# Decoder layer with causal convolution, multiscale pooling and squared-ReLU feed-forward

A Trainium2 kernel in Tile, and a series of changes to it. Each change is traced through the code, then its result is given.

The kernel keeps 256 prompt and 32 sample positions as 288 columns of `xT` and runs every large product as `gemm` calls into PSUM banks from the pools `acc`, `cvp` and `msp`. Each weight block and each activation is split into a high and a low F32R part, and three part products are accumulated in fp32. The sync queue brings in nearly all the weights, ScalarE, VectorE and GpSimd split them and do the elementwise work, and the row factors of the RMS norms are applied after the products as broadcast rows. Convolution and pooling run on `u_all` and `z_all`, which also carry the histories and become the state outputs. Data dependencies tracked per tile order the engines, slot releases order the reuse of buffers, and `issue_after` edges only shape the order on one engine.

## The reference

~~~python
import jax, jax.numpy as jnp
from jax import lax
import numpy as np
D_MODEL = 2048
BATCH = 1
SEQ = 256
DEPTH = 1
DEC_BATCH = 8
DEC_SEQ = 4
PAST_LEN = 2048
PAGE_SIZE = 128
D_MIX = D_MODEL
D_CONV = D_MIX // 2
N_CONV_HEADS = 4
D_POOL = D_MIX - D_CONV
N_POOL_GROUPS = 4
POOL_GROUP_W = D_POOL // N_POOL_GROUPS
POOL_WINDOWS = (2, 4, 8, 16)
POOL_MAX = 16
CONV_W = 31
D_FF = 4 * D_MODEL
D_IN = 2 * D_CONV + D_POOL
EPS = 1e-6
kernel_name = "hymba_style_conformer_conv_multiscale_pool_decoder_step"
def rmsnorm(x, g):
    xf = x.astype(jnp.float32)
    y = xf * lax.rsqrt(jnp.mean(xf * xf, axis=-1, keepdims=True) + EPS)
    return (y * g.astype(jnp.float32)).astype(x.dtype)
def layernorm(x, g, b):
    xf = x.astype(jnp.float32)
    mu = jnp.mean(xf, axis=-1, keepdims=True)
    var = jnp.mean(jnp.square(xf - mu), axis=-1, keepdims=True)
    y = (xf - mu) * lax.rsqrt(var + EPS)
    return (y * g.astype(jnp.float32) + b.astype(jnp.float32)).astype(x.dtype)
def depthwise_causal_conv(u_ext, w, b):
    c = u_ext.shape[-1]
    y = lax.conv_general_dilated(
        u_ext, w[:, None, :].astype(u_ext.dtype), window_strides=(1,), padding="VALID",
        dimension_numbers=("NWC", "WIO", "NWC"), feature_group_count=c)
    return y + b
def multiscale_pool(z_ext, pos0):
    bsz, L, _ = z_ext.shape
    H = POOL_MAX - 1
    T = L - H
    zf = z_ext.astype(jnp.float32).reshape(bsz, L, N_POOL_GROUPS, POOL_GROUP_W)
    cs = jnp.concatenate([jnp.zeros_like(zf[:, :1]), jnp.cumsum(zf, axis=1)], axis=1)
    win = jnp.array(POOL_WINDOWS, dtype=jnp.int32)
    hi = H + 1 + jnp.arange(T, dtype=jnp.int32)
    lo = hi[:, None] - win[None, :]
    g_idx = jnp.arange(N_POOL_GROUPS)[None, :]
    s = cs[:, hi] - cs[:, lo, g_idx]
    pos = pos0 + jnp.arange(T, dtype=jnp.int32)
    cnt = jnp.minimum(win[None, :], pos[:, None] + 1).astype(jnp.float32)
    d = s / cnt[None, :, :, None] - zf[:, H:]
    return d.astype(z_ext.dtype)
def trunk_layer(x, hist_conv, hist_pool, pos0, norm1_g, w_in, b_in, conv_w, conv_b,
                ln_g, ln_b, pool_w, pool_scale, w_out, norm2_g, w_ff1, w_ff2):
    bsz, T, _ = x.shape
    h = rmsnorm(x, norm1_g)
    proj = jnp.einsum("btd,de->bte", h, w_in) + b_in
    a, gate, z = proj[..., :D_CONV], proj[..., D_CONV:2 * D_CONV], proj[..., 2 * D_CONV:]
    u = a * jax.nn.sigmoid(gate)
    u_ext = jnp.concatenate([hist_conv.astype(u.dtype), u], axis=1)
    c = jax.nn.silu(layernorm(depthwise_causal_conv(u_ext, conv_w, conv_b), ln_g, ln_b))
    z_ext = jnp.concatenate([hist_pool.astype(z.dtype), z], axis=1)
    d = multiscale_pool(z_ext, pos0)
    p = jnp.einsum("btgc,gce->btge", d, pool_w).reshape(bsz, T, D_POOL) * pool_scale
    mix = jnp.concatenate([c, p], axis=-1)
    x = x + jnp.einsum("btm,md->btd", mix, w_out)
    h2 = rmsnorm(x, norm2_g)
    f = jnp.square(jax.nn.relu(jnp.einsum("btd,df->btf", h2, w_ff1)))
    x = x + jnp.einsum("btf,fd->btd", f, w_ff2)
    return x, u_ext[:, -(CONV_W - 1):], z_ext[:, -(POOL_MAX - 1):]
def setup_inputs(seed: int = 0) -> dict:
    key = jax.random.key(seed)
    ks = jax.random.split(key, 20)
    n = jax.random.normal
    f32 = jnp.float32
    return {
        "x_prompt": n(ks[0], (BATCH, SEQ, D_MODEL), f32),
        "x_sample": n(ks[1], (DEC_BATCH, DEC_SEQ, D_MODEL), f32),
        "state_conv": 0.5 * n(ks[2], (DEPTH, DEC_BATCH, CONV_W - 1, D_CONV), f32),
        "state_pool": n(ks[3], (DEPTH, DEC_BATCH, POOL_MAX - 1, D_POOL), f32),
        "norm1_g": 1.0 + 0.02 * n(ks[4], (DEPTH, D_MODEL), f32),
        "w_in": n(ks[5], (DEPTH, D_MODEL, D_IN), f32) * D_MODEL ** -0.5,
        "b_in": 0.02 * n(ks[6], (DEPTH, D_IN), f32),
        "conv_w": n(ks[7], (DEPTH, CONV_W, D_CONV), f32) * CONV_W ** -0.5,
        "conv_b": 0.02 * n(ks[8], (DEPTH, D_CONV), f32),
        "ln_g": 1.0 + 0.02 * n(ks[9], (DEPTH, D_CONV), f32),
        "ln_b": 0.02 * n(ks[10], (DEPTH, D_CONV), f32),
        "pool_w": n(ks[11], (DEPTH, N_POOL_GROUPS, POOL_GROUP_W, POOL_GROUP_W), f32) * POOL_GROUP_W ** -0.5,
        "pool_scale": 1.0 + 0.1 * n(ks[12], (DEPTH, D_POOL), f32),
        "w_out": n(ks[13], (DEPTH, D_MIX, D_MODEL), f32) * D_MIX ** -0.5,
        "norm2_g": 1.0 + 0.02 * n(ks[14], (DEPTH, D_MODEL), f32),
        "w_ff1": n(ks[15], (DEPTH, D_MODEL, D_FF), f32) * D_MODEL ** -0.5,
        "w_ff2": n(ks[16], (DEPTH, D_FF, D_MODEL), f32) * D_FF ** -0.5,
        "norm_f": 1.0 + 0.02 * n(ks[17], (D_MODEL,), f32),
    }
def reference(x_prompt, x_sample, state_conv, state_pool, norm1_g, w_in, b_in, conv_w, conv_b,
              ln_g, ln_b, pool_w, pool_scale, w_out, norm2_g, w_ff1, w_ff2, norm_f):
    xp, xs = x_prompt, x_sample
    conv_p, pool_p, conv_s, pool_s = [], [], [], []
    zc = jnp.zeros((BATCH, CONV_W - 1, D_CONV), x_prompt.dtype)
    zp = jnp.zeros((BATCH, POOL_MAX - 1, D_POOL), x_prompt.dtype)
    for l in range(DEPTH):
        params = (norm1_g[l], w_in[l], b_in[l], conv_w[l], conv_b[l], ln_g[l], ln_b[l],
                  pool_w[l], pool_scale[l], w_out[l], norm2_g[l], w_ff1[l], w_ff2[l])
        xp, cp, pp = trunk_layer(xp, zc, zp, 0, *params)
        xs, cs_, ps_ = trunk_layer(xs, state_conv[l], state_pool[l], PAST_LEN, *params)
        conv_p.append(cp); pool_p.append(pp); conv_s.append(cs_); pool_s.append(ps_)
    y_prompt = rmsnorm(xp, norm_f)
    y_sample = rmsnorm(xs, norm_f)
    new_conv_prompt = jnp.stack(conv_p, axis=0)
    new_pool_prompt = jnp.stack(pool_p, axis=0)
    new_conv_sample = jnp.stack(conv_s, axis=0)
    new_pool_sample = jnp.stack(pool_s, axis=0)
    return (y_prompt, y_sample, new_conv_prompt, new_pool_prompt, new_conv_sample, new_pool_sample)
_drawn_inputs = setup_inputs
def setup_inputs(seed=0):
    import zlib
    import numpy as np
    out = dict(_drawn_inputs(seed))
    spreads = {}
    factors = {'conv_b': 3.792, 'ln_g': 6.448, 'ln_b': 7.948, 'norm2_g': 3.435, 'norm_f': 2.812}
    for name, (base, spread) in spreads.items():
        noise = np.random.default_rng([zlib.crc32(name.encode()), seed]).standard_normal(out[name].shape)
        drawn = base * np.exp(spread * noise) if base else spread * noise
        out[name] = __import__('jax').numpy.asarray(drawn.astype(out[name].dtype))
    for name, factor in factors.items():
        out[name] = (out[name] * factor).astype(out[name].dtype)
    return out
~~~

## The kernel

This version passes the check below.

~~~python
import itertools
from contextlib import ExitStack, contextmanager, nullcontext
import concourse.bass as bass
import concourse.tile as tile
from concourse import mybir
from concourse._compat import with_exitstack
from concourse.masks import make_identity
F32 = mybir.dt.float32
F32R = mybir.dt.float32r
AF = mybir.ActivationFunctionType
ALU = mybir.AluOpType
AX = mybir.AxisListType
PSUM = bass.MemoryType.PSUM
P = 128
D = 2048
SEQ = 256
NB, NS = 8, 4
T = SEQ + NB * NS
TB = T // 3
DC = DP = 1024
DFF = 8192
CW = 31
CH = CW - 1
PH = 15
POOL_MAX = 16
EPS = 1e-6
KT = D // P
N8 = DC // P
WINDOWS = (2, 4, 8, 16)
FCH = 2048
US = CH + NS
UO = CH + SEQ
UL = UO + NB * US
ZS = PH + NS
ZO = PH + SEQ
ZL = ZO + NB * ZS
LATER = 1000000
GROUPS = (3, 2, 1, 0)
SEQUENCE = [(_s[0], int(_s[1])) for _s in "c0 c1 c2 c3 c4 p3 c5 p2 P3 c6 p1 P2 p0 P1 c7 P0".split()]
def weight_blocks():
    yield "pool_w", 0, (0, P)
    for kind, i in SEQUENCE:
        if kind != "P":
            cols = (i * P, DC + i * P) if kind == "c" else (2 * DC + 2 * i * P, 2 * DC + (2 * i + 1) * P)
            for r in range(0, D, 1024):
                yield "w_in", r, cols
    for r in (DC, 0):
        for c in range(0, D, 256):
            yield "w_out", r, (c, c + P)
    for ch in range(0, DFF, FCH):
        for c in range(ch, ch + FCH, 256):
            for r in range(0, D, 1024):
                yield "w_ff1", r, (c, c + P)
        for c in range(0, D, 256):
            for r in range(ch, ch + FCH, 1024):
                yield "w_ff2", r, (c, c + P)
TURN = "110100" * 4 + "01" * 6 + "1100" * 3
WAYS = {"c2": "GVGV", "c3": "GDGG", "c4": "GDGD", "p3": "GDDG", "c5": "GDGD", "c": "GGGV", "p": "GVVG", "w0": "VV", "w": "GG", "ff": "VV"}
VEC = (("norm1_g", 16), ("b_in", 24), ("conv_b", 8), ("ln_g", 8), ("ln_b", 8), ("pool_scale", 8), ("norm2_g", 16), ("norm_f", 16))
OFF, NV = {}, 0
for _k, _n in VEC:
    OFF[_k] = NV
    NV += _n
NG = VEC[0][1]
CWO = NV
NV += N8 * CW
@with_exitstack
def trunk_kernel(ctx: ExitStack, tc: tile.TileContext, io):
    nc = tc.nc
    const = ctx.enter_context(tc.tile_pool(name="const", bufs=1))
    rowp = ctx.enter_context(tc.tile_pool(name="rowp", bufs=2))
    wraw = ctx.enter_context(tc.tile_pool(name="wraw", bufs=6))
    wspl = ctx.enter_context(tc.tile_pool(name="wspl", bufs=5))
    actp = ctx.enter_context(tc.tile_pool(name="actp", bufs=8))
    tmpp = ctx.enter_context(tc.tile_pool(name="tmpp", bufs=8))
    prdp = ctx.enter_context(tc.tile_pool(name="prdp", bufs=2))
    acc = ctx.enter_context(tc.tile_pool(name="acc", bufs=2, space=PSUM))
    cvp = ctx.enter_context(tc.tile_pool(name="cvp", bufs=2, space=PSUM))
    msp = ctx.enter_context(tc.tile_pool(name="msp", bufs=1, space=PSUM))
    seen = {}
    def nm(s):
        seen[s] = seen.get(s, 0) + 1
        return f"{s}{seen[s]}"
    @contextmanager
    def later(by=LATER):
        tc.cur_priority += by
        yield
        tc.cur_priority -= by
    def row(name):
        return rowp.tile([P, T], F32, name=nm(name), tag="row")
    def rows(t):
        return t[:, 1:3, :], t[:, 0:4:3, :]
    def act2(name, **kw):
        return rows(actp.tile([P, 4, T], F32R, name=nm(name), **(kw or {"tag": "act"})))
    def tmp(name, n=T, tag="tmp", bufs=2):
        return tmpp.tile([P, n], F32, name=nm(name), tag=tag, bufs=bufs)
    def ms(name):
        return msp.tile([P, 2, 512], F32, name=nm(name), tag="ms")
    def f32(t):
        return t.bitcast(F32)
    def both(r):
        return r[:, None, :T].to_broadcast([P, 2, T])
    def windows(ap, n):
        (step, parts), (far, groups), (near, size) = ap.ap
        return bass.AP(ap.tensor, ap.offset, [[step, parts], [far, groups], [near, size - n + 1], [near, n]])
    def samples(ap, n):
        return ap.rearrange("p (b t) -> p b t", t=n)
    vec = const.tile([P, NV], F32, name="vec")
    xT = const.tile([P, KT, T], F32, name="xT")
    u_all = const.tile([P, N8, UL], F32, name="u_all")
    zp = ctx.enter_context(tc.tile_pool(name="zp", bufs=1))
    z_all = zp.tile([P, N8, ZL], F32, name="z_all", tag="z")
    def v(key, j):
        return vec[:, OFF[key] + j : OFF[key] + j + 1]
    def raw_tile():
        return wraw.tile([P, 4, 256], F32, name=nm("wr"), tag="wr")
    blocks = iter(range(5, io["w"].shape[0]))
    def load():
        src, raw = io["w"][next(blocks)], []
        for h in range(2):
            raw.append((raw_tile(), src[:, 4 * h : 4 * h + 4, :]))
            nc.sync.dma_start(*raw[-1])
        return raw
    def load_pool(g):
        raw, src = raw_tile(), io["w"][0]
        nc.sync.dma_start(raw[:, 0:2, :], src[:, 2 * g : 2 * g + 2, :])
        return raw
    raws = []
    def by_pair(t):
        return t[:].rearrange("p (i k) c -> p i k c", i=2)
    def first_weights(k, queue, blocks):
        src = io["w"][1 + k // 8 : 4 + k // 8 : 2].rearrange("b p k c -> p b k c")
        queue.dma_start(raws[k // 2][:, blocks], src[:, blocks, k % 8 : k % 8 + 2, :])
    def first_load(k):
        raws.append(by_pair(raw_tile()))
        nc.sync.dma_start(xT[:, k : k + 2, :], io["xT"][:, k : k + 2, :])
        if k:
            first_weights(k, nc.sync, slice(0, 2))
        else:
            first_weights(k, nc.scalar, slice(0, 1))
            first_weights(k, nc.sync, slice(1, 2))
    nc.sync.dma_start(vec[:, 0:NG], io["vec"][:, 0:NG])
    for k in range(0, 12, 2):
        first_load(k)
    ones = const.tile([P, P], F32, name="ones")
    nc.vector.memset(ones, 1.0 / DC)
    few = const.tile([P, 1], F32, name="few")
    def load_table(func, src):
        return nc.scalar.activation(few[: src.shape[0], :], src, func, bias=ones[: src.shape[0], 0:1], scale=0.0)
    load_table(AF.Abs_reciprocal_sqrt, ones[:, 0:1])
    warm = ms("warm")
    for j in range(13):
        nc.tensor.matmul(warm[:, 0, 0:P], ones, ones, start=True, stop=True)
    ident = const.tile([TB, TB], F32, name="ident", padded_shape=[TB, TB + 40])
    make_identity(nc, ident)
    rcnt = const.tile([P, 2 * POOL_MAX - 3], F32, name="rcnt")
    for w in WINDOWS:
        for t in range(w - 1):
            nc.gpsimd.memset(rcnt[:, w - 2 + t : w - 1 + t], w / (t + 1))
    nc.gpsimd.memset(u_all[:, :, 0:CH], 0.0)
    means = const.tile([P, P], F32R, name="means")
    nc.vector.tensor_scalar(means, ones, DC / D, None, op0=ALU.mult)
    means_c = const.tile([P, P], F32R, name="means_c")
    nc.gpsimd.tensor_scalar(means_c, ones, 1.0, None, op0=ALU.mult)
    cst = const.tile([P, 48], F32, name="cst")
    eps, mean_d = cst[:, 0:1], cst[:, 1:2]
    nc.vector.memset(eps, EPS)
    nc.vector.memset(mean_d, 1.0 / D)
    def inverse_root(mean, y, t, out, after=None):
        nc.scalar.activation(y, mean, AF.Abs_reciprocal_sqrt, bias=eps[: y.shape[0], :])
        if after is not None:
            load_table(after, y[:, 0:1])
        nc.vector.scalar_tensor_tensor(out=t, in0=mean, scalar=EPS, in1=y, op0=ALU.add, op1=ALU.mult)
        nc.vector.scalar_tensor_tensor(out=t, in0=t, scalar=-0.5, in1=y, op0=ALU.mult, op1=ALU.mult)
        nc.vector.scalar_tensor_tensor(out=out, in0=t, scalar=1.5, in1=y, op0=ALU.add, op1=ALU.mult)
    def rsqrt_sums(parts, column, after=None):
        pq = ms("pt")
        pt = pq[:TB, 0, 0:3]
        for n, t in enumerate(parts):
            for j in range(3):
                last = mm(pt[:, j : j + 1], t[:, j * TB : (j + 1) * TB], column, start=n + j == 0, stop=n == len(parts) - 1 and j == 2)
        st = const.tile([TB, 9], F32, name=nm("st"))
        s = [st[:, 3 * j : 3 * j + 3] for j in range(3)]
        inverse_root(pt, *s, after=after)
        return s[2], pq[:, 1, :T], last
    def spread(sums):
        s, pr, _ = sums
        for j in range(3):
            last = mm(pr[:, j * TB : (j + 1) * TB], s[:, j : j + 1].to_broadcast([TB, P]), ident, start=j == 0, stop=j == 2)
        return pr, last
    turns = {}
    def split_part(raw, src, hi, lo, way):
        nc.scalar.copy(hi, raw)
        if way == "D":
            nc.scalar.activation(lo, f32(hi), AF.Copy, scale=-1.0)
            nc.gpsimd.dma_start(lo, src, accum_op=ALU.add)
        elif way == "V":
            nc.vector.tensor_tensor(lo, raw, f32(hi), op=ALU.subtract)
        else:
            for j in range(0, raw.shape[1], 2):
                nc.gpsimd.tensor_tensor(lo[:, j : j + 2, :], raw[:, j : j + 2, :], f32(hi[:, j : j + 2, :]), op=ALU.subtract)
    def spl():
        return [wspl.tile([P, 4, 256], F32R, name=nm("w" + part), tag="w" + part) for part in ("hi", "lo")]
    def columns(hi, lo, k, m):
        return hi[:, k, m * P : (m + 1) * P], lo[:, k, m * P : (m + 1) * P]
    def split(halves, stage="ff"):
        parts = []
        for raw, src in halves:
            turns[stage] = turns.get(stage, -1) + 1
            parts.append(spl())
            ways = WAYS.get(stage) or WAYS[stage[0]]
            split_part(raw, src, *parts[-1], ways[turns[stage] % len(ways)])
        return lambda k, m: columns(*parts[k // 4], k % 4, m)
    chain = []
    def mm(*args, **kw):
        with tc.issue_after(chain[-1]) if chain else nullcontext():
            last = nc.tensor.matmul(*args, **kw)
        if chain:
            chain[0] = last.ins
        return last
    def gemm(banks, rhs, m_outer=False, between={}, classes="", by_part=False):
        n = len(rhs)
        gets = ready.pop(0)
        todo, begins = [], {}
        if by_part:
            for k in range(0, n, 2):
                sets = [range(len(banks))] if k else [range(2), range(2, len(banks))]
                for last, ms_ in enumerate(sets, 1 - len(sets)):
                    for part, (w, x) in enumerate(((0, 0), (1, 0), (0, 1))):
                        if last == 0:
                            begins[len(todo)] = (k, None, k + 1)[part]
                        todo += [(k + (1 - d if x else d), m, w, x) for m in ms_ for d in range(2)]
        else:
            pairs = [(k, m) for k in range(0, n, 2) for m in range(len(banks))]
            if m_outer:
                pairs.sort(key=lambda km: km[1])
            for k, m in pairs:
                if m == 0:
                    begins[len(todo)] = k
                todo += [(k + d, m, w, x) for d, w, x in ((0, 0, 0), (1, 0, 0), (0, 1, 0), (1, 1, 0), (1, 0, 1), (0, 0, 1))]
        head = todo[: len(classes)]
        for j, c in enumerate(classes):
            todo[j] = next(p for p in head if (p[0] + p[3]) % 2 == int(c))
            head.remove(todo[j])
        ends = {m: [f(j for j, p in enumerate(todo) if p[1] == m) for f in (min, max)] for m in range(len(banks))}
        ahead = None
        for j, (k, m, w, x) in enumerate(todo):
            if begins.get(j) in between:
                ahead = between[begins[j]]()
            with tc.issue_after(ahead.ins) if ahead is not None and not chain else nullcontext():
                last = mm(banks[m][:, :T], gets[k // 8](k % 8, m)[w], rhs[k][x], start=j == ends[m][0], stop=j == ends[m][1])
        ready.extend(itertools.islice(weights, 1))
        return last.ins
    def bank2():
        return acc.tile([P, 2, 512], F32, name=nm("ac"), tag="ac")
    def each(bk):
        return [bk[:, m, :] for m in range(2)]
    def halves(x2):
        return [(x2[0][:, m, :], x2[1][:, m, :]) for m in range(2)]
    hx, firsts = [], []
    def first_split(k0):
        firsts.append([by_pair(t) for t in spl()])
        raw, hi, lo = raws[k0 // 2], *firsts[k0 // 2]
        blocks = [slice(i, i + 1) for i in range(2)] if k0 < 4 else [slice(0, 2)]
        hx.extend(halves(act2("hx")))
        nc.scalar.copy(hi[:, blocks[0]], raw[:, blocks[0]])
        for k in range(k0, k0 + 2):
            if k == 0:
                first = nc.vector.tensor_scalar(hx[k][0], xT[:, k, :], v("norm1_g", k), None, op0=ALU.mult)
            else:
                nc.scalar.activation(hx[k][0], xT[:, k, :], AF.Copy, scale=v("norm1_g", k))
        for b in blocks[1:]:
            nc.scalar.copy(hi[:, b], raw[:, b])
        for b in blocks:
            with tc.issue_after(first.ins) if k0 == 0 else nullcontext():
                nc.vector.tensor_tensor(lo[:, b], raw[:, b], f32(hi[:, b]), op=ALU.subtract)
        for k in (k0 + 1, k0):
            hh, hl = hx[k]
            nc.vector.scalar_tensor_tensor(out=hl, in0=xT[:, k, :], scalar=v("norm1_g", k), in1=f32(hh), op0=ALU.mult, op1=ALU.subtract)
    for k in range(0, KT, 2):
        if k >= 12:
            first_load(k)
        first_split(k)
    nc.sync.dma_start(vec[:, NG:NV], io["vec"][:, NG:NV])
    korder = [2 * g + m for g in GROUPS for m in range(2)]
    def pool_weights(g):
        raw, (hi, lo) = load_pool(g), spl()
        split_part(raw[:, 0:2, :], None, hi[:, 0:2, :], lo[:, 0:2, :], "V")
        return lambda k, m: columns(hi, lo, k, m)
    def weight_groups():
        yield [lambda k, m, h=h: [t[:, m // 2, k % 2, m % 2 * P : (m % 2 + 1) * P] for t in firsts[4 * h + k // 2]] for h in range(2)]
        for kind, i in SEQUENCE[2:]:
            yield [pool_weights(i)] if kind == "P" else [split(load(), f"{kind}{i}") for _ in range(2)]
        for j in range(8):
            get = split(load(), f"w{j}")
            yield [lambda k, m, get=get: get(korder[k], m)]
        for _ in range(8):
            yield [split(load())]
        for _ in range(2 * DFF // 256):
            yield [split(load()) for _ in range(2)]
    weights = weight_groups()
    ready = [next(weights)]
    scratch = z_all[:].rearrange("p k t -> p (k t)")[:, 0 : 5 * 2 * T].rearrange("p (n k t) -> p n k t", n=5, t=T)
    tot = [scratch[:, 0], scratch[:, 1]]
    def squares():
        nc.scalar.copy(scratch[:, :, :, 0:1], f32(firsts[2][0])[:, 1, 1, 0:10].rearrange("p (n k t) -> p n k t", n=5, t=1))
        for q in range(8):
            xq = xT[:, 2 * q : 2 * q + 2, :]
            a = q // 4
            dst = scratch[:, 2 + q % 3] if q % 4 else tot[a]
            nc.scalar.activation(dst, xq, AF.Square)
            if q % 4:
                nc.vector.tensor_tensor(tot[a], tot[a], dst, op=ALU.add)
        nc.vector.tensor_tensor(tot[0], tot[0], tot[1], op=ALU.add)
        nc.vector.tensor_tensor(tot[0][:, 0, :], tot[0][:, 0, :], tot[0][:, 1, :], op=ALU.add)
        return [tot[0][:, 0, :]]
    rb = row("rb")
    cs, pcs = [], []
    sum_c = tmpp.tile([P, 2, T], F32, name="sum_c", tag="ag2", bufs=2)
    def history(i):
        nc.sync.dma_start(u_all[:, i, UO:UL], io["hist_c"][:, i, :])
    def conv_products(i, **kw):
        history(i)
        banks = each(bank2())
        gemm(banks, hx, **kw)
        return banks
    def conv_pair(i, banks):
        up = u_all[:, i, 0:UO]
        us = samples(u_all[:, i, UO:UL], US)
        ta, gate = [b[:, :T] for b in banks]
        for b in (gate, ta):
            nc.vector.tensor_tensor(b, b, rb, op=ALU.mult)
        tg = tmpp.tile([P, 2, T], F32, name=nm("tg"), tag="ag", bufs=2)[:, 0, :]
        nc.scalar.activation(tg, gate, AF.Sigmoid, bias=v("b_in", 8 + i))
        for out, a, b in ((up[:, CH:UO], ta[:, :SEQ], tg[:, :SEQ]), (us[:, :, CH:US], samples(ta[:, SEQ:T], NS), samples(tg[:, SEQ:T], NS))):
            nc.vector.scalar_tensor_tensor(out=out, in0=a, scalar=v("b_in", i), in1=b, op0=ALU.add, op1=ALU.mult)
        if i % 2 == 0:
            cs.append(actp.tile([P, 2, T], F32, name=nm("c"), tag="c", bufs=4))
        c = cs[i // 2][:, i % 2, :]
        with later():
            if i % 2 == 0:
                pcs.append(cvp.tile([P, 2, SEQ], F32, name=nm("pc"), tag="cv"))
            pc = pcs[i // 2][:, i % 2, :]
            cwv = vec[:, CWO + i * CW : CWO + (i + 1) * CW]
            nc.scalar.activation(pc, up[:, 0:SEQ], AF.Identity, bias=v("conv_b", i), scale=cwv[:, 0:1])
            for w in range(1, CW):
                dst = pc if w < CW - 1 else c[:, 0:SEQ]
                nc.vector.scalar_tensor_tensor(out=dst, in0=up[:, w : w + SEQ], scalar=cwv[:, w : w + 1], in1=pc, op0=ALU.mult, op1=ALU.add)
            prd = prdp.tile([P, NB, NS, CW + 1], F32, name=nm("prd"), tag="prd")
            nc.scalar.activation(prd[:, :, :, CW], ones[:, 0 : NB * NS].rearrange("p (b t) -> p b t", t=NS), AF.Identity, bias=v("conv_b", i), scale=0.0)
            nc.gpsimd.tensor_tensor(prd[:, :, :, 0:CW], windows(us, CW), cwv[:, None, None, :].to_broadcast([P, NB, NS, CW]), op=ALU.mult)
            cso = c[:, SEQ:T]
            nc.vector.tensor_reduce(samples(cso, NS), prd, axis=AX.X, op=ALU.add)
            if i % 2 and 1 < i < N8 - 1:
                for m in range(2):
                    nc.gpsimd.tensor_tensor(sum_c[:, m, :], (cs[0] if i == 3 else sum_c)[:, m, :], cs[i // 2][:, m, :], op=ALU.add)
            if i == N8 - 2:
                for part in (sum_c[:, 1, :], c):
                    nc.gpsimd.tensor_tensor(sum_c[:, 0, :], sum_c[:, 0, :], part, op=ALU.add)
    dd = {}
    def pool_group(g):
        nc.sync.dma_start(z_all[:, 2 * g : 2 * g + 2, ZO:ZL], io["hist_p"][:, 2 * g : 2 * g + 2, :])
        bk = bank2()
        gemm(each(bk), hx)
        z = z_all[:, 2 * g : 2 * g + 2, :]
        tz = tmpp.tile([P, 2, T], F32, name=nm("tz"), tag="ag", bufs=2)
        nc.vector.tensor_tensor(tz, bk[:, :, :T], both(rb), op=ALU.mult)
        for m in range(2):
            b_in = v("b_in", 16 + 2 * g + m)
            nc.scalar.activation(z[:, m, PH:ZO], tz[:, m, 0:SEQ], AF.Identity, bias=b_in)
            nc.scalar.activation(samples(z[:, m, ZO:ZL], ZS)[:, :, PH:ZS], samples(tz[:, m, SEQ:T], NS), AF.Identity, bias=b_in)
        s, w = z, 1
        while w < WINDOWS[g]:
            s2 = tmpp.tile([P, 2, ZL], F32, name=nm("s"), tag="s", bufs=2)
            for m in range(2):
                nc.gpsimd.tensor_tensor(s2[:, m, 2 * w - 1 :], s[:, m, 2 * w - 1 :], s[:, m, w - 1 : ZL - w], op=ALU.add)
            s, w = s2, 2 * w
        d = tmpp.tile([P, 2, T], F32, name=nm("d"), tag="ag2", bufs=2)
        first_sums = s[:, :, PH : PH + w - 1]
        nc.gpsimd.tensor_tensor(first_sums, first_sums, rcnt[:, None, w - 2 : 2 * w - 3].to_broadcast([P, 2, w - 1]), op=ALU.mult)
        nc.vector.scalar_tensor_tensor(out=d[:, :, 0:SEQ], in0=s[:, :, PH:ZO], scalar=1.0 / w, in1=z[:, :, PH:ZO], op0=ALU.mult, op1=ALU.subtract)
        news = [x[:, :, ZO:ZL].rearrange("p m (b t) -> p m b t", t=ZS)[:, :, :, PH:] for x in (s, z)]
        nc.gpsimd.tensor_scalar(news[0], news[0], 1.0 / w, None, op0=ALU.mult)
        nc.gpsimd.tensor_tensor(d[:, :, SEQ:T].rearrange("p m (b t) -> p m b t", t=NS), news[0], news[1], op=ALU.subtract)
        dh, dl = act2("dx", tag="p", bufs=4)
        nc.scalar.copy(dh, d)
        nc.vector.tensor_tensor(dl, d, f32(dh), op=ALU.subtract)
        dd[g] = dh, dl
    mixp = {}
    def pool_products(g):
        bk = ms("pp")
        gemm(each(bk), halves(dd[g]))
        for m, (mh, ml) in enumerate(halves(dd[g])):
            i = 2 * g + m
            nc.scalar.activation(mh, bk[:, m, :T], AF.Copy, scale=v("pool_scale", i))
            nc.vector.scalar_tensor_tensor(out=ml, in0=bk[:, m, :T], scalar=v("pool_scale", i), in1=f32(mh), op0=ALU.mult, op1=ALU.subtract)
            mixp[i] = (mh, ml)
    for i in range(2):
        history(i)
    diag = []
    pair0 = each(bank2())
    pair1 = [cvp.tile([P, 512], F32, name=nm("ac"), tag="cv") for m in range(2)]
    def first_sums():
        diag.append(rsqrt_sums(squares(), mean_d, AF.Sigmoid))
        return diag[0][2]
    def first_rows():
        pr, last = spread(diag[0])
        nc.scalar.copy(rb, pr)
        return last
    chain.append(gemm(pair0 + pair1, hx, between={15: first_sums}, classes="01" * 18 + TURN, by_part=True))
    third = conv_products(2, between={2: first_rows}, classes="01" * 9 + TURN)
    nc.gpsimd.memset(z_all[:, :, 0:PH], 0.0)
    conv_pair(0, pair0)
    conv_pair(1, pair1)
    conv_pair(2, third)
    for kind, i in SEQUENCE[3:]:
        if (kind, i) == ("P", 1):
            chain.clear()
        if kind == "c":
            conv_pair(i, conv_products(i, classes=TURN if i == 5 else ""))
        elif kind == "p":
            pool_group(i)
        else:
            pool_products(i)
    load_table(AF.Abs_reciprocal_sqrt, f32(mixp[1][0])[:, 0:1])
    with later(2 * LATER):
        nc.sync.dma_start(io["u_out"], u_all[:, :, UO - CH : UL])
        nc.sync.dma_start(io["z_out"], z_all[:, :, ZO - PH : ZL])
    norm = {}
    def low_part(eng, lo, part, hi):
        nc.scalar.copy(hi, part)
        if eng is nc.vector:
            eng.scalar_tensor_tensor(out=lo, in0=part, scalar=1.0, in1=f32(hi), op0=ALU.mult, op1=ALU.subtract)
        else:
            eng.tensor_tensor(lo, part, f32(hi), op=ALU.subtract)
    hm = actp.tile([P, 4, T], F32R, name="hm", tag="act")
    low_part(nc.gpsimd, hm[:, 0, :], sum_c[:, 0, :], hm[:, 1, :])
    low_part(nc.vector, hm[:, 2, :], cs[-1][:, 1, :], hm[:, 3, :])
    def products(bank, parts):
        for j, part in enumerate(parts):
            last = mm(bank, means_c, part, start=j == 0, stop=j == len(parts) - 1)
        return last
    def ln_mean():
        norm["mean"] = ms("pmean")[:, 0, :T]
        return products(norm["mean"], [hm[:, j, :] for j in (1, 0, 3, 2)])
    def ln_sums():
        with later(-LATER):
            ssc = None
            for c in cs:
                nc.vector.tensor_tensor(c, c, norm["mean"][:, None, :].to_broadcast([P, 2, T]), op=ALU.subtract)
                q = tmpp.tile([P, 2, T], F32, name=nm("q2"), tag="ag" if ssc is None else "ag2", bufs=2)
                nc.scalar.activation(q, c, AF.Square)
                if ssc is None:
                    ssc = q
                else:
                    nc.vector.scalar_tensor_tensor(out=ssc, in0=ssc, scalar=1.0, in1=q, op0=ALU.mult, op1=ALU.add)
            nc.vector.scalar_tensor_tensor(out=ssc[:, 0, :], in0=ssc[:, 0, :], scalar=1.0, in1=ssc[:, 1, :], op0=ALU.mult, op1=ALU.add)
            hs = actp.tile([P, 4, T], F32R, name="hs", tag="act")
            low_part(nc.vector, hs[:, 0, :], ssc[:, 0, :], hs[:, 1, :])
            bk, rl = ms("pt"), row("rl")
            last = products(bk[:, 0, :T], [hs[:, 1, :], hs[:, 0, :]])
            norm["rows"] = bk[:, 1, :T]
            inverse_root(bk[:, 0, :T], rl, norm["rows"], norm["rows"], after=AF.Silu)
        return last
    BETWEEN = {5: {4: ln_mean}, 6: {6: ln_sums}}
    behind = nullcontext()
    for g in range(8):
        bk = bank2()
        with behind:
            last = gemm(each(bk), [mixp[k] for k in korder], between=BETWEEN.get(g, {}), classes=TURN if g == 2 else "")
        behind = tc.issue_after(last) if g > 3 else nullcontext()
        x2 = xT[:, 2 * g : 2 * g + 2, :]
        nc.vector.tensor_tensor(x2, x2, bk[:, :, :T], op=ALU.add)
    mixc = []
    for j, c in enumerate(cs):
        with later(-LATER):
            n = tmpp.tile([P, 2, T], F32, name=nm("n"), tag="ag", bufs=2)
            nc.vector.tensor_tensor(n, c, norm["rows"][:, None, :].to_broadcast([P, 2, T]), op=ALU.mult)
            for m in range(2):
                i = 2 * j + m
                nc.scalar.activation(n[:, m, :], n[:, m, :], AF.Silu, bias=v("ln_b", i), scale=v("ln_g", i))
            mh, ml = act2("mx")
            nc.scalar.copy(mh, n)
            nc.vector.scalar_tensor_tensor(out=ml, in0=n, scalar=1.0, in1=f32(mh), op0=ALU.mult, op1=ALU.subtract)
        mixc += halves((mh, ml))
    x1 = []
    ss2 = row("ss2")
    last = None
    for g in range(8):
        bk = bank2()
        last = gemm(each(bk), mixc, classes=TURN if g == 2 else "")
        x2 = xT[:, 2 * g : 2 * g + 2, :]
        nc.vector.tensor_tensor(x2, x2, bk[:, :, :T], op=ALU.add)
        if g < 4:
            a2 = halves(act2("ax", tag="p", bufs=4))
        elif g < 6:
            if g == 4:
                ax45 = zp.tile([P, N8 * ZL], F32R, name="ax45", tag="z")
                ax45 = ax45[:, 32 : 32 + 8 * T].rearrange("p (g r t) -> p g r t", g=2, r=4)
            a2 = halves(rows(ax45[:, g - 4]))
        else:
            a2 = []
            for m in range(2):
                t2 = actp.tile([P, 2, T], F32R, name=nm("ax"), tag="c", bufs=4)
                a2.append((t2[:, 1 - m, :], t2[:, m, :]))
        for m, (ah, al) in enumerate(a2):
            k = 2 * g + m
            xk = xT[:, k, :]
            nc.scalar.activation(ah, xk, AF.Copy, scale=v("norm2_g", k))
            nc.vector.scalar_tensor_tensor(out=al, in0=xk, scalar=v("norm2_g", k), in1=f32(ah), op0=ALU.mult, op1=ALU.subtract)
            x1.append((ah, al))
            if k == 0:
                nc.scalar.activation(ss2, xk, AF.Square)
            else:
                q2 = tmp("q")
                nc.scalar.activation(q2, xk, AF.Square)
                nc.gpsimd.tensor_tensor(ss2, ss2, q2, op=ALU.add)
    rows2 = []
    def second_rows():
        hl = actp.tile([P, 4, T], F32R, name="hl", tag="act")
        hi, lo = hl[:, 1, :], hl[:, 0, :]
        nc.scalar.copy(hi, ss2)
        nc.vector.tensor_tensor(lo, ss2, f32(hi), op=ALU.subtract)
        bk, r2 = ms("mean2"), row("r2")
        mean, root = bk[:, 0, :T], bk[:, 1, :T]
        mm(mean, means, hi, start=True, stop=False)
        last = mm(mean, means, lo, start=False, stop=True)
        inverse_root(mean, r2, root, r2)
        rows2.append(r2)
        return last
    for ch in range(DFF // FCH):
        fx, done = [], []
        for g in range(FCH // 256):
            bk = bank2()
            gemm(each(bk), x1, between={2: second_rows} if ch == 0 and g == 1 else {}, classes="01" * 6 + TURN if ch == 0 and g == 1 else "")
            if ch == 0 and g == 2:
                chain.clear()
            done.append(bk)
            if ch or g:
                for bk in done:
                    t = tmpp.tile([P, 2, T], F32, name=nm("t"), tag="ag", bufs=2)
                    nc.vector.scalar_tensor_tensor(out=t, in0=bk[:, :, :T], scalar=0.0, in1=both(rows2[0]), op0=ALU.max, op1=ALU.mult)
                    f = tmpp.tile([P, 2, T], F32, name=nm("f"), tag="ag2", bufs=2)
                    nc.scalar.activation(f, t, AF.Square)
                    fh, fl = act2("fx")
                    nc.scalar.copy(fh, f)
                    nc.vector.tensor_tensor(fl, f, f32(fh), op=ALU.subtract)
                    fx += halves((fh, fl))
                done = []
        last = ch == DFF // FCH - 1
        for g in range(8):
            bk = bank2()
            banks = each(bk)
            if last and g == 7:
                banks[1] = bank2()[:, 1, :]
            gemm(banks, fx, m_outer=last and g == 7)
            for m in range(2):
                k = 2 * g + m
                xk = xT[:, k, :]
                if last:
                    nc.vector.tensor_tensor(xk, xk, banks[m][:, :T], op=ALU.add)
                    if k == 0:
                        ssf = row("ssf")
                        nc.scalar.activation(ssf, xk, AF.Square)
                    else:
                        qf = tmp("q")
                        nc.scalar.activation(qf, xk, AF.Square)
                        if k < KT - 1:
                            nc.vector.tensor_tensor(ssf, ssf, qf, op=ALU.add)
                    nc.scalar.activation(xk, xk, AF.Copy, scale=v("norm_f", k))
                elif m:
                    x2 = xT[:, 2 * g : 2 * g + 2, :]
                    nc.vector.tensor_tensor(x2, x2, bk[:, :, :T], op=ALU.add)
    ends, again = ms("ends"), cvp.tile([P, 512], F32, name="again", tag="cv")[:, :T]
    sums_f, rows_f = ends[:TB, 0, 0:3], ends[:, 1, :T]
    idle = cvp.tile([P, 512], F32, name="idle", tag="cv")
    for n, (part, busy) in enumerate(((ssf, 3), (qf, 4))):
        for j in range(3):
            last = nc.tensor.matmul(sums_f[:, j : j + 1], part[:, j * TB : (j + 1) * TB], mean_d[:, 0:1], start=n + j == 0, stop=n == 1 and j == 2)
        with tc.issue_after(last.ins):
            for j in range(busy):
                nc.tensor.matmul(idle[:, 0:P], ones, ones, start=True, stop=True)
    root, first, s_f = [cst[:TB, 2 + 3 * j : 5 + 3 * j] for j in range(3)]
    inverse_root(sums_f, root, first, s_f)
    for spread_f in (rows_f, again):
        for j in range(3):
            nc.tensor.matmul(spread_f[:, j * TB : (j + 1) * TB], s_f[:, j : j + 1].to_broadcast([TB, P]), ident, start=j == 0, stop=j == 2)
    rf = row("rf")
    queues = (nc.sync, nc.scalar)
    def finish(eng, r, pieces):
        for j, (k0, n) in enumerate(pieces):
            xk = xT[:, k0 : k0 + n, :]
            eng.tensor_tensor(xk, xk, r[:, None, :].to_broadcast([P, n, T]), op=ALU.mult)
            queues[j % 2].dma_start(io["yT"][:, k0 : k0 + n, :], xk)
    finish(nc.vector, rows_f, ((0, 1), (1, 1), (2, 2), (4, 2), (6, 3), (9, 3)))
    nc.scalar.copy(rf, again)
    finish(nc.gpsimd, rf, [(k, 1) for k in range(12, KT)])
def kernel(**inputs):
    import numpy as np
    import concourse.bacc as _bacc
    import concourse.tile as _tile
    from concourse import mybir as _mybir
    from concourse.bass_utils import run_bass_kernel_spmd as _run
    a = {k: np.asarray(x) for k, x in inputs.items()}
    def cols(x):
        return x.reshape(-1, P).T
    def history(x, room):
        h = x.shape[1]
        x = np.pad(x, ((0, 0), (0, NS), (0, 0))).reshape(NB, room, N8, P)
        return x.transpose(3, 2, 0, 1).reshape(P, N8, NB * room)
    def block(name, row, cols):
        w = a[name].reshape(-1, a[name].shape[-1])[row : row + 1024]
        w = np.concatenate([w[:, c : c + P] for c in cols], axis=1)
        return w.reshape(8, P, 256).transpose(1, 0, 2)
    conv_w = a["conv_w"][0].reshape(CW, N8, P).transpose(2, 1, 0).reshape(P, N8 * CW)
    x = np.concatenate([a["x_prompt"].reshape(SEQ, D), a["x_sample"].reshape(NB * NS, D)])
    arrays = {
        "vec": np.concatenate([cols(a[k].reshape(-1)) for k, _ in VEC] + [conv_w], axis=1),
        "xT": x.T.reshape(KT, P, T).transpose(1, 0, 2),
        "hist_c": history(a["state_conv"][0], US),
        "hist_p": history(a["state_pool"][0], ZS),
        "w": np.stack([block(*b) for b in weight_blocks()]),
    }
    arrays = {f"in_{k}": np.ascontiguousarray(x) for k, x in arrays.items()}
    outs = {"yT": (P, KT, T), "u_out": (P, N8, UL - UO + CH), "z_out": (P, N8, ZL - ZO + PH)}
    nc = _bacc.Bacc("TRN2", target_bir_lowering=False, num_devices=1)
    io = {k[3:]: nc.dram_tensor(k, x.shape, _mybir.dt.from_np(x.dtype), kind="ExternalInput").ap() for k, x in arrays.items()}
    for k, shape in outs.items():
        io[k] = nc.dram_tensor(f"out_{k}", shape, F32, kind="ExternalOutput").ap()
    with _tile.TileContext(nc, schedule_with_timeline_sim=True) as tc:
        trunk_kernel(tc, io)
    r = _run(nc, [arrays], core_ids=[0]).results[0]
    y = r["out_yT"].transpose(1, 0, 2).reshape(D, T).T
    def state(x, h):
        x = x.transpose(2, 1, 0).reshape(-1, N8 * P)
        return x[None, None, :h], x[h:].reshape(1, NB, h + NS, N8 * P)[:, :, NS:]
    cp, cs = state(r["out_u_out"], CH)
    pp, ps = state(r["out_z_out"], PH)
    return tuple(np.ascontiguousarray(o) for o in (y[:SEQ].reshape(1, SEQ, D), y[SEQ:].reshape(NB, NS, D), cp, pp, cs, ps))
~~~

## The check

Each version is built for the chip and then run in the instruction-level simulator with its race detector on. The run must end, and the outputs must be finite and agree with the reference within bounds. A version can fail by a data race (a PSUM bank conflict among them), a semaphore race, a deadlock, NaN or inf, wrong values, a read of memory that it has not written, or a refusal by the build. The simulator fills memory that was never written with NaN and refuses most reads of bytes that still belong to an earlier tile. Tile gives a tile its slot at its first write; tiles of one tag take their slots in the order in which the code first writes them, while other ready work may be reordered; a deadlock over slots is found when the kernel is built.

## Change 1, to the kernel above

~~~diff
--- before.py
+++ after.py
@@ -266,14 +266,13 @@
         nc.scalar.copy(hi[:, blocks[0]], raw[:, blocks[0]])
         for k in range(k0, k0 + 2):
             if k == 0:
-                first = nc.vector.tensor_scalar(hx[k][0], xT[:, k, :], v("norm1_g", k), None, op0=ALU.mult)
+                nc.vector.tensor_scalar(hx[k][0], xT[:, k, :], v("norm1_g", k), None, op0=ALU.mult)
             else:
                 nc.scalar.activation(hx[k][0], xT[:, k, :], AF.Copy, scale=v("norm1_g", k))
         for b in blocks[1:]:
             nc.scalar.copy(hi[:, b], raw[:, b])
         for b in blocks:
-            with tc.issue_after(first.ins) if k0 == 0 else nullcontext():
-                nc.vector.tensor_tensor(lo[:, b], raw[:, b], f32(hi[:, b]), op=ALU.subtract)
+            nc.vector.tensor_tensor(lo[:, b], raw[:, b], f32(hi[:, b]), op=ALU.subtract)
         for k in (k0 + 1, k0):
             hh, hl = hx[k]
             nc.vector.scalar_tensor_tensor(out=hl, in0=xT[:, k, :], scalar=v("norm1_g", k), in1=f32(hh), op0=ALU.mult, op1=ALU.subtract)
@@ -407,8 +406,8 @@
         pr, last = spread(diag[0])
         nc.scalar.copy(rb, pr)
         return last
-    chain.append(gemm(pair0 + pair1, hx, between={15: first_sums}, classes="01" * 18 + TURN, by_part=True))
-    third = conv_products(2, between={2: first_rows}, classes="01" * 9 + TURN)
+    chain.append(gemm(pair0 + pair1, hx, classes="01" * 18 + TURN, by_part=True))
+    third = conv_products(2, between={2: first_sums, 4: first_rows}, classes="01" * 15 + TURN)
     nc.gpsimd.memset(z_all[:, :, 0:PH], 0.0)
     conv_pair(0, pair0)
     conv_pair(1, pair1)
~~~

The change drops the `issue_after` edge on the first `lo` subtractions and moves `first_sums` into the `gemm` of `conv_products(2`, where `first_rows` shifts from `k` 2 to `k` 4, with a longer `classes` string. Two things are to be checked: whether each `lo` subtraction still waits for its `hi` and `raw` without that edge, and whether `firsts[7]` can get the slot of `firsts[2]`, which `squares` reads, before the first `gemm` needs it.

Each subtraction names `lo[:, b]`, `raw[:, b]` and `f32(hi[:, b])`. The load writes `raw`, `nc.scalar.copy` writes `hi`, and both are tracked as producers of the subtraction's inputs. The removed edge led from the `tensor_scalar` that writes `hx[0][0]`, a tile the subtraction does not touch. The wait for `hi` and `raw` stands without it.

The `whi` tag has 5 slots and `first_split` fills 8 tiles, so `firsts[7]` needs three of the earlier tiles released, for which `firsts[0]`, `firsts[1]` and `firsts[2]` serve. The readers of that `hi` tile are one `lo` subtraction, 16 matmuls of `k` 4 and 5, and the first copy in `squares`. That copy needs only the finished `hi` tile and makes the first write of `z_all`, so it is ready early although the code now places it after the first `gemm`. The first `gemm` reorders only 36 + 48 = 84 of 192 entries, 24 per pair of `k`; `k` 4 and 5 lie inside, 14 and 15 at the tail.

In the third product `first_sums` stands at entry 12 and `first_rows` at 24, so `diag[0]` exists when read. Its `classes` string has 78 characters, 39 of each class, and the first 78 entries of `todo` hold 39 of each.

Verdict: it passes the check.

Result: the version passed the check.

## Change 2, to the kernel above

~~~diff
--- before.py
+++ after.py
@@ -272,8 +272,7 @@
         for b in blocks[1:]:
             nc.scalar.copy(hi[:, b], raw[:, b])
         for b in blocks:
-            with tc.issue_after(first.ins) if k0 == 0 else nullcontext():
-                nc.vector.tensor_tensor(lo[:, b], raw[:, b], f32(hi[:, b]), op=ALU.subtract)
+            nc.vector.tensor_tensor(lo[:, b], raw[:, b], f32(hi[:, b]), op=ALU.subtract)
         for k in (k0 + 1, k0):
             hh, hl = hx[k]
             nc.vector.scalar_tensor_tensor(out=hl, in0=xT[:, k, :], scalar=v("norm1_g", k), in1=f32(hh), op0=ALU.mult, op1=ALU.subtract)
~~~

The change removes the `issue_after(first.ins)` edge, so the first `lo` subtractions may be issued before the `tensor_scalar` that writes `hx[0][0]`. Two things are to be checked: whether each `lo[:, b]` subtraction still waits for the `hi[:, b]` copy and the `raw[:, b]` load, and whether every reader of `hx[0]` and `lo` is ordered by data dependencies alone.

The `hi[:, b]` copy on ScalarE reads `raw[:, b]`, and the subtraction on VectorE reads both. The load writes `raw`, so load to copy to subtraction is a chain of tracked reads after writes. The dropped edge came from the `tensor_scalar`, which reads `xT` and `norm1_g` and writes a part of an `act` tile. Neither instruction reads what the other writes. The subtraction still waits for its two inputs in either issue order.

`hx[0][0]` has one writer and two kinds of reader: the `scalar_tensor_tensor` that takes it as `in1=f32(hh)`, and matmuls that take it as `rhs[0][0]`. `lo` of `firsts[0]` is read through the weight lambda, by 8 matmuls of the first `gemm` (two `k`, four banks, `w` equal to 1). All of these name the tiles they read, so each waits for its writer.

The `wlo` slot of `firsts[0]` passes to `firsts[5]` after those 8 matmuls, and no edge runs back from them to the `tensor_scalar`. Either order yields the same values.

Verdict: it passes the check.

Result: the version passed the check.

## Change 3, to the kernel above

~~~diff
--- before.py
+++ after.py
@@ -460,7 +460,7 @@
             bk, rl = ms("pt"), row("rl")
             last = products(bk[:, 0, :T], [hs[:, 1, :], hs[:, 0, :]])
             norm["rows"] = bk[:, 1, :T]
-            inverse_root(bk[:, 0, :T], rl, norm["rows"], norm["rows"], after=AF.Silu)
+            inverse_root(bk[:, 0, :T], tmp("root"), rl, norm["rows"], after=AF.Silu)
         return last
     BETWEEN = {5: {4: ln_mean}, 6: {6: ln_sums}}
     behind = nullcontext()
~~~

The change gives `inverse_root` in `ln_sums` a new `tmp("root")` tile for `y` and `rl` for `t`, leaving `norm["rows"]` as the output only. Two things are to be checked: whether the `tmp` tag's two slots serve `root` and the later `q` tiles without a circular wait, and whether each vector instruction in `inverse_root` has at most one tensor input in PSUM.

`tmp` uses the tag `tmp` with `bufs=2`, which before held only `q` tiles: 15 in the `x1` loop and 15 in the last feed-forward loop. `root` is now the first tile of the tag, `q` for `k` 1 takes the second slot, and `q` for `k` 2 needs one of the two released, `root` or `q` for `k` 1. The accessors of `root` all lie in `inverse_root`; the last is the instruction that writes `norm["rows"]`. The `q` tiles depend on products over `mixc`, whose `n` reads `norm["rows"]`. The dependency runs one way, from `root` to `q`, so there is no circle, and the tag gains no slot.

The three vector instructions read as follows. The first takes `mean`, bank 0 of `pt` in PSUM, and `root` in SBUF. The second takes `rl` and `root`, both SBUF. The third takes the same two and writes fp32 into bank 1 as `norm["rows"]`. That is one PSUM input, then none, then none.

`rl` is last read by that third instruction, before `r2` reuses its `row` slot.

Verdict: it passes the check.

Result: the version passed the check.

## Change 4, on top of change 3

~~~diff
--- before.py
+++ after.py
@@ -525,7 +525,7 @@
         mean, root = bk[:, 0, :T], bk[:, 1, :T]
         mm(mean, means, hi, start=True, stop=False)
         last = mm(mean, means, lo, start=False, stop=True)
-        inverse_root(mean, r2, root, r2)
+        inverse_root(mean, root, r2, r2)
         rows2.append(r2)
         return last
     for ch in range(DFF // FCH):
~~~

The change makes `inverse_root` in `second_rows` keep `y` in `root`, a bank of the `mean2` tile, and both `t` and the output in `r2`. Two things are to be checked: whether each `scalar_tensor_tensor` in `inverse_root` reads at most one tensor input from PSUM, and whether `r2` may serve as both `t` and `out` without losing a value still needed.

In `second_rows`, `bk` comes from `ms("mean2")`, whose pool `msp` has `space=PSUM`. `mean` is `bk[:, 0, :T]` and `root` is `bk[:, 1, :T]`, so both lie in PSUM, in two banks. With `y` set to `root`, the activation reads `mean` and the `eps` column and is legal. The next instruction is `scalar_tensor_tensor(out=t, in0=mean, scalar=EPS, in1=y, ...)`: `in0` is in PSUM and `in1` is in PSUM, two tensor inputs where one is allowed. The scalar is an immediate and does not count, and separate banks do not help.

The chip would suffer too. The Trainium skill's page "PSUM — Partial Sum Buffer" says the second such input is read as zeros without an error, which would make `t` zero and the row 1.5 times `root`.

`r2` in both roles is harmless: the second and third instructions work element by element on one access pattern, `y` survives in `root`, and each has one PSUM input. The build already stops at the first vector instruction of `inverse_root`, when `gemm` calls `second_rows`.

Verdict: the build refuses it.

Result: the version was refused by the build.

~~~text
AssertionError: scalar_tensor_tensor: in0 and in1 cannot both be in PSUM; an instruction reads at most one non-scalar input from PSUM (copy one to SBUF first)
  line 535, in trunk_kernel: gemm(each(bk), x1, between={2: second_rows} if ch == 0 and g == 1 else {}, classes="01" * 6 + TURN if ch == 0 and g == 1 else "")
  line 249, in gemm: ahead = between[begins[j]]()
  line 528, in second_rows: inverse_root(mean, root, r2, r2)
  line 173, in inverse_root: nc.vector.scalar_tensor_tensor(out=t, in0=mean, scalar=EPS, in1=y, op0=ALU.add, op1=ALU.mult)
~~~

## Change 5, to the kernel above

~~~diff
--- before.py
+++ after.py
@@ -407,8 +407,8 @@
         pr, last = spread(diag[0])
         nc.scalar.copy(rb, pr)
         return last
-    chain.append(gemm(pair0 + pair1, hx, between={15: first_sums}, classes="01" * 18 + TURN, by_part=True))
-    third = conv_products(2, between={2: first_rows}, classes="01" * 9 + TURN)
+    chain.append(gemm(pair0 + pair1, hx, classes="01" * 18 + TURN, by_part=True))
+    third = conv_products(2, between={2: first_sums, 4: first_rows}, classes="01" * 15 + TURN)
     nc.gpsimd.memset(z_all[:, :, 0:PH], 0.0)
     conv_pair(0, pair0)
     conv_pair(1, pair1)
~~~

The change moves `first_sums` from the first `gemm` into that of `conv_products(2`, where `first_rows` shifts from `k` 2 to `k` 4, and lengthens its `classes` string. Two things are to be checked: whether the head of `todo` holds the entries of each class that the longer string asks for, and whether `firsts[7]` can get the slot of `firsts[2]`, which `squares` reads, before the first `gemm` needs it.

The product of `conv_products(2` has 16 `k` and 2 banks, so `todo` holds 16 groups of six. In a group the parity of `p[0] + p[3]` runs 0, 1, 0, 1, 0, 1. The new string has 30 + 48 = 78 characters, so `head` is exactly 13 groups with 39 entries of each class. `"01" * 15` asks for 15 of each, and `TURN` for 12 + 6 + 6 = 24 of each, again 39 and 39. Every `next` finds an entry.

`whi` has 5 slots, so `firsts[7]` waits for the release of three of the earlier tiles, for which `firsts[0]`, `firsts[1]` and `firsts[2]` serve. The copy in `squares` that reads `firsts[2][0]` depends on that `hi` tile alone and makes the first write of `z_all` in its single slot. It needs no matmul, so its later place in the code does not hold it back. The matmuls of `k` 4 and 5 lie in the first 84 of 192 entries, those of 14 and 15 after them.

`first_sums` at entry 12 fills `diag` before `first_rows` at 24 reads it, and `rb` is written before `conv_pair` uses it.

Verdict: it passes the check.

Result: the version passed the check.

## Change 6, to the kernel above

~~~diff
--- before.py
+++ after.py
@@ -525,7 +525,8 @@
         mean, root = bk[:, 0, :T], bk[:, 1, :T]
         mm(mean, means, hi, start=True, stop=False)
         last = mm(mean, means, lo, start=False, stop=True)
-        inverse_root(mean, r2, root, r2)
+        nc.scalar.activation(root, mean, AF.Sqrt, bias=eps)
+        inverse_root(mean, root, r2, r2)
         rows2.append(r2)
         return last
     for ch in range(DFF // FCH):
@@ -581,6 +582,7 @@
             for j in range(busy):
                 nc.tensor.matmul(idle[:, 0:P], ones, ones, start=True, stop=True)
     root, first, s_f = [cst[:TB, 2 + 3 * j : 5 + 3 * j] for j in range(3)]
+    nc.scalar.activation(root, sums_f, AF.Sqrt, bias=eps[:TB, :])
     inverse_root(sums_f, root, first, s_f)
     for spread_f in (rows_f, again):
         for j in range(3):
~~~

The change adds a `Sqrt` activation into `root` before two `inverse_root` calls, and in `second_rows` passes `root` as `y` with `r2` as `t` and output. Two things are to be checked: whether the `Sqrt` values in `root` are overwritten before any instruction reads them, and whether each `scalar_tensor_tensor` of `inverse_root` has at most one tensor input in PSUM.

`nc.scalar.activation(root, mean, AF.Sqrt, bias=eps)` fills `bk[:, 1, :T]`. The first line of `inverse_root` is an activation with `y` as output, and `y` is `root`, so the same 288 columns are written again. No instruction between them reads `root`. The second added line fills `cst[:TB, 2:5]`, which its own `inverse_root` rewrites in the same way. The square roots reach no reader, so they alter no value.

`mean` and `root` are banks 0 and 1 of `ms("mean2")`, a tile of the PSUM pool `msp`. The first vector instruction of `inverse_root` takes `in0=mean` and `in1=y`, which is now `root`: two tensor inputs from PSUM. The Trainium skill's page "PSUM — Partial Sum Buffer" allows a VectorE instruction one, and says the second would be read as zeros.

At the later call `sums_f` is in PSUM and `root` is in `cst` in SBUF, one PSUM input, which is legal. It is not reached: `second_rows` is called from the `gemm` of `ch` 0 and `g` 1, and the build stops there.

Verdict: the build refuses it.

Result: the version was refused by the build.

~~~text
AssertionError: scalar_tensor_tensor: in0 and in1 cannot both be in PSUM; an instruction reads at most one non-scalar input from PSUM (copy one to SBUF first)
  line 536, in trunk_kernel: gemm(each(bk), x1, between={2: second_rows} if ch == 0 and g == 1 else {}, classes="01" * 6 + TURN if ch == 0 and g == 1 else "")
  line 249, in gemm: ahead = between[begins[j]]()
  line 529, in second_rows: inverse_root(mean, root, r2, r2)
  line 173, in inverse_root: nc.vector.scalar_tensor_tensor(out=t, in0=mean, scalar=EPS, in1=y, op0=ALU.add, op1=ALU.mult)
~~~
